# A change to a kernel

A Trainium2 kernel in raw Bass. Each change is traced through the code before it is run; then its result is given, and at the end why.

## The inputs

From the reference program:

~~~python
D_MODEL = 1024
BATCH = 1
SEQ = 512
DEPTH = 1
DEC_BATCH = 8
DEC_SEQ = 4
PAST_LEN = 2048
PAGE_SIZE = 128
MIX_WIDTH = D_MODEL
GROUP_WIDTH = MIX_WIDTH // 4
CONV_W = 4
MOBA_HEADS = 4
MOBA_DH = GROUP_WIDTH // MOBA_HEADS
MOBA_BLOCK = 256
MOBA_TOPK = 3
MOBA_QBLOCK = 128
SSM_HEADS = 4
SSM_HEADDIM = GROUP_WIDTH // SSM_HEADS
SSM_GROUPS = 2
SSM_DSTATE = 128
SSM_CHUNK = 128
SSM_CONV_DIM = GROUP_WIDTH + 2 * SSM_GROUPS * SSM_DSTATE
HGRN_HEADS = 4
HGRN_DK = GROUP_WIDTH // HGRN_HEADS
HGRN_DV = GROUP_WIDTH // HGRN_HEADS
GDN_HEADS = 4
GDN_DK = GROUP_WIDTH // GDN_HEADS
GDN_DV = GROUP_WIDTH // GDN_HEADS
GDN_CONV_DIM = 3 * GROUP_WIDTH
LIN_CHUNK = 64
N_MEM = 256
X_HEADS = 4
X_DH = D_MODEL // X_HEADS
FFN_HIDDEN = -(-8 * D_MODEL // (3 * 256)) * 256
IN_COLS = sum(IN_SIZES)
kernel_name = 'hybrid_moba_ssd_hgrn2_gdn_decoder_step'
~~~

The reference program's inputs, by name, type and shape:

~~~text
x_prompt: float32 [1, 512, 1024]
x_sample: float32 [8, 4, 1024]
mem_prompt: float32 [1, 256, 1024]
cache_moba_k: float32 [1, 160, 128, 4, 64]
cache_moba_v: float32 [1, 160, 128, 4, 64]
page_table: int32 [8, 16]
cache_mem_k: float32 [1, 8, 256, 4, 256]
cache_mem_v: float32 [1, 8, 256, 4, 256]
state_ssm_conv: float32 [1, 8, 3, 768]
state_ssm: float32 [1, 8, 4, 64, 128]
state_hgrn: float32 [1, 8, 4, 64, 64]
state_gdn_conv: float32 [1, 8, 3, 768]
state_gdn: float32 [1, 8, 4, 64, 64]
n_mix_pre: float32 [1, 1024]
n_mix_post: float32 [1, 1024]
w_in: float32 [1, 1024, 3852]
w_out: float32 [1, 1024, 1024]
ssm_conv_w: float32 [1, 4, 768]
ssm_conv_b: float32 [1, 768]
ssm_dt_bias: float32 [1, 4]
ssm_a_log: float32 [1, 4]
ssm_d: float32 [1, 4]
ssm_norm: float32 [1, 256]
hgrn_lb_raw: float32 [1, 256]
hgrn_norm: float32 [1, 64]
gdn_conv_w: float32 [1, 4, 768]
gdn_a_log: float32 [1, 4]
gdn_dt_bias: float32 [1, 4]
gdn_norm: float32 [1, 64]
n_x_pre: float32 [1, 1024]
n_x_post: float32 [1, 1024]
mem_norm: float32 [1, 1024]
w_xq: float32 [1, 1024, 1024]
w_xkv: float32 [1, 1024, 2048]
w_xo: float32 [1, 1024, 1024]
n_f_pre: float32 [1, 1024]
n_f_post: float32 [1, 1024]
w_gu: float32 [1, 1024, 5632]
w_down: float32 [1, 2816, 1024]
~~~

## The kernel

This version passes the check below. Parts that the changes do not touch are left out, as marked.

~~~python
from contextlib import ExitStack
import concourse.bass as bass
from concourse import mybir
F32 = mybir.dt.float32
F32R = mybir.dt.float32r
I32 = mybir.dt.int32
ALU = mybir.AluOpType
ACT = mybir.ActivationFunctionType
AXX = mybir.AxisListType.X
P = 128
D = 1024
KD = D // P
SEQ = 512
NB, TS = 8, 4
NS = NB * TS
T = SEQ + NS
HT = T // 2
GW = D // 4
H = 4
DH = GW // H
PAGE, NPAGE = 128, 16
MOBA_BLOCK = 256
NBLK = PAGE * NPAGE // MOBA_BLOCK
PAST = PAGE * NPAGE
# ... lines 25 to 30 left out
SCALE = DH ** -0.5
XSCALE = XDH ** -0.5
SLOPE = [2.0 ** (-8.0 * (h + 1) / H) for h in range(H)]
C_MQ, C_MK, C_MV, C_Z, C_XBC, C_HQ, C_HF, C_HI, C_HG, C_GQKV, C_GZ = 0, 2, 4, 6, 8, 14, 16, 18, 20, 22, 28
# ... lines 35 to 37 left out
TILES = [(i * P, P, 7) for i in range(SEQ // P)] + [(SEQ, NS, 2)]
# ... lines 39 to 42 left out
def build(nc, a, o):
# ... lines 44 to 47 left out
    def S(name):
        if name not in sems:
            sems[name] = ctx.enter_context(nc.semaphore(name))
        return sems[name]
    with ctx:
        def sb(name, shape, dt=F32):
            return ctx.enter_context(nc.sbuf_tensor(name, shape, dt))
        def sb2(name, shape):
            at = (nc.sbuf_base + 31) // 32 * 32
            return sb(name, shape), nc.alloc_sbuf_tensor_at(name + "_parts", shape, F32R, offset=at)
        XT = sb("XT", [P, KD, T])
        XN, XN_R = sb2("XN", [P, KD * T])
        OM, OM_R = sb2("OM", [P, KD, T])
        PROJ, PROJ_R = sb2("PROJ", [P, NPROJ * T])
        NW, NH, WSZ = 3, 3, 8 * P
        W = sb("W", [P, NW * WSZ])
# ... lines 64 to 70 stand in the diff
        PTAB = sb("PTAB", [1, P], I32)
        PS = [ctx.enter_context(nc.psum_tensor(f"PS{i}", [P, 2, 512], F32)) for i in range(4)]
        def bank(i):
            return PS[i // 2][:, i % 2, :]
        def pair(i):
            return PS[i][:, :, 0:HT]
        def carve(buf, at, *shape):
            n = 1
            for s in shape:
                n *= s
            v = buf[:, at:at + n]
            if len(shape) == 2:
                v = v.rearrange("p (a b) -> p a b", b=shape[1])
            elif len(shape) == 3:
                v = v.rearrange("p (a b c) -> p a b c", b=shape[1], c=shape[2])
            return v
        class Carver:
            def __init__(self, buf, at=0, size=None):
                self.buf, self.at = buf, at
            def __call__(self, *shape):
                v = carve(self.buf, self.at, *shape)
                n = 1
                for s in shape:
                    n *= s
                self.at += n
                assert self.at <= self.buf.shape[1], (self.at, self.buf.shape)
                return v
        proj = PROJ[:, :].rearrange("p (c t) -> p c t", t=T)
        xn = XN[:, :].rearrange("p (c t) -> p c t", t=T)
        c = Carver(CN)
# ... lines 101 to 114 left out
        sm = Carver(SM, NROWS)
# ... lines 116 to 146 left out
        def raw_chunk(n):
            return W[:, n % NW * WSZ:n % NW * WSZ + chunks[n][1] * chunks[n][2]]
        def load_chunks(eng, n0, n1):
            for n in range(n0, n1):
                src, nk, ncol, _, _ = chunks[n]
# ... lines 152 to 156 left out
        def split_hi(s, upto, end=None):
            for n in range(parts_made["hi"], min(upto, len(chunks) if end is None else end)):
                _, nk, ncol, _, _ = chunks[n]
                s.wait_ge(S(f"weights_in{n % NW}"), 16 * (n // NW + 1))
                if n >= NH:
                    s.wait_ge(S(chunks[n - NH][3]), chunks[n - NH][4])
                nc.scalar.activation(W_HI[:, n % NH, 0:nk * ncol], raw_chunk(n), ACT.Copy)\
                    .then_inc(S("weights_hi"), 1)
                parts_made["hi"] = n + 1
        def split_lo(g, upto):
            for n in range(parts_made["lo"], min(upto, len(chunks))):
                _, nk, ncol, _, _ = chunks[n]
                g.wait_ge(S("weights_hi"), n + 1)
                nc.gpsimd.tensor_tensor(W_LO[:, n % NH, 0:nk * ncol], raw_chunk(n),
                                        W_HI[:, n % NH, 0:nk * ncol].bitcast(F32), ALU.subtract).then_inc(S("weights_split"), 1)
                parts_made["lo"] = n + 1
        def weights(pe, n):
            _, nk, ncol, _, _ = chunks[n]
            pe.wait_ge(S("weights_split"), n + 1)
            return [b[:, n % NH, 0:nk * ncol].rearrange("p (k n) -> p k n", n=ncol) for b in (W_HI, W_LO)]
# ... lines 177 to 182 left out
        def tr(out, in_, k):
            return nc.tensor.transpose(out, in_, ident[0:k, 0:k])
# ... lines 185 to 187 left out
        def link(ins, e="v"):
            links[e] += 1
            ins.then_inc(S(chain_name[e]), 1)
            chain_eng[e].wait_ge(S(chain_name[e]), links[e])
        def after(eng, name):
            eng.wait_ge(S("stage_ended"), 3 * (STAGES.index(name) + 1))
        V, A, G = nc.vector, nc.scalar, nc.gpsimd
        cumtok = sm(NT, 8)
        rsq = sb("RSQ", [P, T])
        mp_dist = rsq[:, 0:SEQ]
# ... lines 198 to 207 left out
        rows_t = SC[0:H, 4 * T:8 * T].rearrange("p (c t) -> p c t", t=T)
        rows_d = OM[0:H, 2:4, :]
        rawc = carve(SC, 0, 4, T)
        cw_in = carve(SC, 16 * T, 12, 27)
        cw_out = OM[0:27, 0:3, :].rearrange("p a b -> p (a b)")[:, 0:12 * P]
        m = Carver(SC)
        kvs = m(2 * GW)
        kvtok = m(4, 2 * GW)
        mp_s = m(4, SEQ)
        mp_pt = OM[:, 2:4, 0:SEQ]
# ... lines 218 to 224 stand in the diff
        ms_kown = m(2, NS)
        ms_gate = m(8)
        ms_gt = m(8, 8)
        ms_eq = m(8, 8)
# ... lines 229 to 234 stand in the diff
        ms_qp = m(2, NB, 32)
        ms_o = ms_qp.rearrange("p a b c -> p a (b c)")
        ms_vown = m(2 * P)
        ms_pown = m(P)
        ms_rowtmp = sm(NS)
        mr = sm(1)
        tr_ = sm(1)
        g8 = sm(NB)
        cr = sm(1)
        ltm = sm(8, 8)
        xc = proj[:, C_XBC:C_XBC + 6, :]
# ... lines 246 to 248 left out
        m = Carver(SC, NS)
# ... lines 250 to 258 left out
        s_g = carve(SC, 8528, 2 * P), carve(SC, 8528 + 2 * P, 2 * P)
        s_h0 = carve(XN, 4 * T, NB, 2, P)
        s_dec = sm(2, NB)
        m = Carver(SC)
        h_b = proj[:, C_HF:C_HF + 2, :]
# ... lines 264 to 269 left out
        m = Carver(SC)
# ... lines 271 to 282 left out
        g_norm = XN[0:H, 1216:1216 + T], SC[0:H, 8528:8528 + T]
        m = Carver(XN, 4 * T)
# ... lines 285 to 289 left out
        memt = carve(SC, 0, KD, MEM)
        memn = carve(SC, KD * MEM, KD, MEM)
# ... lines 292 to 295 left out
        m = Carver(SC)
        cx_s = m(4, MEM)
        cx_pt = m(2, 2, SEQ)
# ... lines 299 to 302 left out
        cx_o = carve(SC, 0, 2, D)
        cx_qp = carve(XN, 0, KD, NB, 32)
        cx_slots = [carve(PROJ, 6 * D + KD * T, 2 * D), carve(PROJ, 8 * D + KD * T, 2 * D), carve(SC, 9200 - 2 * D, 2 * D),
# ... lines 306 to 309 left out
        f_g = carve(SC, 14 * T, 2, T)
# ... lines 311 to 314 left out
        def pages_sem(n):
            return S(f"pages{n % NPG}_in"), 64 * (n // NPG + 1)
        def load_pages(eng, quarters):
            for n in quarters:
# ... lines 319 to 322 left out
                m_ = n - NPG
                if 0 <= m_ < 32:
                    eng.wait_ge(S("satt_turned"), 2 * m_ + 2)
                elif m_ >= 32:
# ... lines 327 to 329 left out
                for i in range(4):
                    eng.dma_start(pages[:, n % NPG, i, :],
# ... lines 332 to 334 left out
        def _(sp):
            def ld(dst, src, name):
                sp.dma_start(dst, src).then_inc(S(name), 16)
# ... lines 338 to 366 left out
            load_pages(sp, [n for n in range(NPG) if issuer(n) == "sync"])
            sp.dma_start(s_h0, a["state_ssm"][0].rearrange("b (c e) q n -> (e q) b c n", e=2)).then_inc(S("state_in"), 16)
            sp.wait_ge(S("kv_out"), NT)
            for kv in range(2):
                for i in range(4):
                    ld(o["moba_kp" if kv == 0 else "moba_vp"][0, 0].rearrange("s h d -> s (h d)")[i * P:(i + 1) * P, :],
                       kvtok[:, i, kv * GW:(kv + 1) * GW], "moba_kv_out")
                ld(o["moba_ks" if kv == 0 else "moba_vs"][0].rearrange("b t h d -> (b t) (h d)"),
                   kvs[0:NS, kv * GW:(kv + 1) * GW], "moba_kv_out")
            load_pages(sp, [n for n in range(NPG, 64) if issuer(n) == "sync"])
# ... lines 377 to 447 left out
        def g_prompt_table(g):
# ... lines 449 to 452 left out
            fill(mp_dist, [[-1, SEQ]], 384, 1, ALU.is_ge, NEG).then_inc(S("mp_table"), 1)
        def g_moba_tables(g):
# ... lines 455 to 469 left out
            G.tensor_copy(ms_bias[:, PAST:PAST + NS], ms_bias[:, PAST:PAST + NS].bitcast(I32)).then_inc(S("ms_tables"), 1)
        def tt(out, x, y, op):
            return V.tensor_tensor(out, x, y, op)
        def bc(ap, shape):
            return ap.to_broadcast(shape)
# ... lines 475 to 494 left out
        def root_scalar(s, n):
            SUMS["s"] += 1
            s.wait_ge(S("norm_sum"), SUMS["s"])
            A.activation(rsq[:, 0:n].rearrange("p (j t) -> p j t", j=2), PS[0][:, :, 0:n // 2], ACT.Sqrt,
                         bias=eps, scale=1.0 / D).then_inc(S("norm_root"), 1)
        def scale_vector(v, src, n, gain, dst, add=None, parts=None):
# ... lines 501 to 503 left out
            for k in range(KD):
# ... lines 505 to 509 left out
                else:
                    link(last)
                    tt(add[:, k, :], add[:, k, :], dst[:, k, :], ALU.add).then_inc(S("residual"), 1)
# ... lines 513 to 521 left out
        INPUTS = {
# ... lines 523 to 530 left out
        def part_hi(s, name, k):
            x, hi, _ = INPUTS[name]
# ... lines 533 to 535 left out
        def part_lo(v, name, k):
            x, hi, lo = INPUTS[name]
            v.wait_ge(S("part_hi"), IN_BEFORE[name] + k + 1)
            tt(lo(k), x(k), hi(k).bitcast(F32), ALU.subtract).then_inc(S("part_lo"), 1)
# ... lines 540 to 545 left out
        def operand(name, k, cols):
            _, hi, lo = INPUTS[name]
# ... lines 548 to 593 left out
        def gemm_scalar(s, name, ntile, dst):
            def even(i):
                A.activation(halves(dst(i)), pair(i % 4), ACT.Copy).then_inc(S("gemm_out_s"), 1)
            gemm_loop_scalar(s, name, ntile, even)
        def gemm_vector(v, name, ntile, dst):
            for i in range(1, ntile, 2):
                v.wait_ge(S("gemm_mm"), GEMM_MM[name] + i + 1)
                V.tensor_copy(halves(dst(i)), pair(i % 4)).then_inc(S("gemm_out_v"), 1)
# ... lines 602 to 613 left out
        def params_tensor(pe):
            pe.wait_ge(S("params_in"), 16 * 34)
            tr(bank(2)[:, 0:NROWS], rows_in[0:NROWS, :], NROWS).then_inc(S("turned"), 1)
# ... lines 617 to 632 left out
        def params_scalar(s):
            s.wait_ge(S("turned"), 11)
            scopy(ups[:, :, :, 0:3], bank(4)[:, 0:288].rearrange("p (c b w) -> p c b w", b=NB, w=3)).then_inc(S("turned_out_s"), 1)
# ... lines 636 to 643 left out
        def scopy(o_, i_):
            return A.activation(o_, i_, ACT.Copy)
# ... lines 646 to 685 left out
        def kv_tensor(pe):
            for i, (t0, w, _) in enumerate(TILES):
                for k in range(4):
                    last = tr(bank(i)[0:w, k * P:(k + 1) * P], proj[:, C_MK + k, t0:t0 + w], P)
                last.then_inc(S("kv_turned"), 1)
        def kv_vector(v):
            for i, (t0, w, _) in enumerate(TILES):
                v.wait_ge(S("kv_turned"), i + 1)
                dst = kvtok[:, i, :] if i < 4 else kvs[0:NS, :]
                V.tensor_copy(dst, bank(i)[0:w, :]).then_inc(S("kv_out"), 1)
        def mp_scores(pe, j):
# ... lines 697 to 699 left out
            r = slice((h % 2) * 64, (h % 2) * 64 + 64)
            nk = (i + 1) * P
            mm(bank(j % 2)[:, 0:nk], proj[r, C_MQ + h // 2, i * P:(i + 1) * P], proj[r, C_MK + h // 2, 0:nk], True, True)\
                .then_inc(S("att_scores"), 1)
        def mp_turn(pe, j):
# ... lines 705 to 708 left out
            for k in range(i + 1):
                last = tr(bank(2 + j % 2)[:, k * P:(k + 1) * P], mp_s[:, j % 4, k * P:(k + 1) * P], P)
            last.then_inc(S("att_turned"), 1)
        def mp_pv(pe, j):
# ... lines 713 to 716 left out
            for k in range(i + 1):
                last = mm(bank(4)[(h % 2) * 64:(h % 2) * 64 + 64, (h // 2) * P:(h // 2 + 1) * P],
                          kvtok[:, k, GW + h * DH:GW + (h + 1) * DH], mp_pt[:, j % 2, k * P:(k + 1) * P], k == 0, k == i)
# ... lines 720 to 736 left out
        def moba_prompt_vector(v):
# ... lines 738 to 741 left out
            def first_(j):
# ... lines 743 to 747 left out
                V.scalar_tensor_tensor(mp_s[:, j % 4, 0:nk], bank(j % 2)[:, 0:nk], SCALE / SLOPE[h], mp_dist[:, SEQ - nk:SEQ],
                                       ALU.mult, ALU.add).then_inc(S("mp_biased"), 1)
                v.wait_ge(S("mp_biased"), j + 1)
                link(V.tensor_reduce(mp_stat[:, 0, j:j + 1], mp_s[:, j % 4, 0:nk], AXX, ALU.max, negate=True))
                V.tensor_scalar(mp_stat[:, 0, j:j + 1], mp_stat[:, 0, j:j + 1], SLOPE[h], None, ALU.mult).then_inc(S("att_max"), 1)
            def second(j):
                nk = (j // H + 1) * P
                v.wait_ge(S("att_exp"), j + 1)
                link(V.reciprocal(mp_stat[:, 2, j:j + 1], mp_stat[:, 1, j:j + 1]))
# ... lines 757 to 774 left out
        def moba_prompt_scalar(s):
            yield
            s.wait_ge(S("conv_states_out"), 16 * 4)
            def ex(j):
                nk = (j // H + 1) * P
                s.wait_ge(S("att_max"), j + 1)
                A.activation(mp_s[:, j % 4, 0:nk], mp_s[:, j % 4, 0:nk], ACT.Exp, bias=mp_stat[:, 0, j:j + 1], scale=SLOPE[j % H],
                             accum_out=mp_stat[:, 1, j:j + 1]).then_inc(S("att_exp"), 1)
# ... lines 783 to 794 left out
        def moba_sample_tensor(pe):
            def turn(j):
# ... lines 797 to 801 left out
                for i in range(4):
                    last = tr(bank(5 + j % 2)[:, i * P:(i + 1) * P], pages[:, n % NPG, i, c_ * P:(c_ + 1) * P], P)
                last.then_inc(S("satt_turned"), 1)
            def score(j):
# ... lines 806 to 808 left out
                if j % 16 == 0:
                    pe.wait_ge(S("ms_scores_out"), j // 16 + 1)
# ... lines 811 to 823 left out
                    turn(j)
                yield
            for _ in range(4):
                yield
            pe.wait_ge(S("satt_exp"), 1)
            for i in range(4):
                if i >= 2:
                    pe.wait_ge(S("satt_pt_out"), i - 1)
                for k in range(4):
                    last = tr(bank(5 + i % 2)[:, k * P:(k + 1) * P], ms_s[:, (4 * i + k) * P:(4 * i + k + 1) * P], P)
# ... lines 834 to 840 stand in the diff
                mm(bank(7)[:, e * GW:(e + 1) * GW], ms_pown[0:NS, :], ms_vown[0:NS, :], e == 0, False)
            for n in range(32, 64):
                pg, e = divmod(n - 32, 2)
                pe.wait_ge(*pages_sem(n))
                for g_ in range(4):
                    r = slice(32 * g_, 32 * g_ + 32)
                    last = mm(bank(7)[r, e * GW:(e + 1) * GW], st_all[:, pg, r], pages[:, n % NPG, g_, :], False, pg == NPAGE - 1)
                last.then_inc(S("ms_values_used"), 1)
                yield
            yield
            pe.wait_ge(S("satt_o"), 1)
            pe.wait_ge(S("g_beta"), 6)
            pick = ident.rearrange("p (g e h t) -> p g e h t", e=2, h=H, t=TS)
            for e in range(2):
                for c_ in range(2):
                    for h2 in range(2):
                        last = mm(bank(5)[h2 * 64:h2 * 64 + 64, c_ * NS:(c_ + 1) * NS].rearrange("p (g e t) -> p g e t", e=2, t=TS)[:, :, e, :],
                                  ms_o[:, e, (2 * c_ + h2) * DH:(2 * c_ + h2 + 1) * DH], pick[:, :, e, 2 * c_ + h2, :], True, True)
            last.then_inc(S("satt_pv"), 1)
            yield
            yield
        def moba_rows_vector(v):
            v.wait_ge(S("ms_tables"), 1)
# ... lines 864 to 878 stand in the diff
            for h2 in range(2):
# ... lines 880 to 886 stand in the diff
            for e in range(2):
                last = V.tensor_copy(ms_qp.rearrange("p c (g e) r -> p c g e r", e=2)[:, :, :, e, 16 * e:16 * e + 16],
                                     ms_q.rearrange("p c (g e r) -> p c g e r", e=2, r=16)[:, :, :, e, :])
# ... lines 890 to 901 stand in the diff
            link(tt(ms_eq, gm, gn, ALU.is_equal))
            link(tt(ms_eq, ms_eq, ltm, ALU.mult))
# ... lines 904 to 932 stand in the diff
                    s.wait_ge(S("satt_turned"), j + 1)
                    if j >= 2:
                        s.wait_ge(S("satt_scored"), j - 1)
                    scopy(ms_kt[j % 2], bank(5 + j % 2)).then_inc(S("keys_turned_s"), 1)
                if j >= 2 and (j - 2) % 16 == 15:
                    s.wait_ge(S("satt_scored"), j - 1)
                    q = (j - 2) // 16
                    scopy(ms_s[:, q * 512:(q + 1) * 512], bank(7)).then_inc(S("ms_scores_out"), 1)
                yield
# ... lines 942 to 948 stand in the diff
                scopy(st_all[:, 4 * i:4 * i + 4, :], bank(5 + i % 2).rearrange("p (n k) -> p n k", k=P)).then_inc(S("satt_pt_out"), 1)
                yield
            s.wait_ge(S("satt_pt"), 5)
            scopy(ms_pown[0:NS, :], bank(5)[0:NS, 0:P]).then_inc(S("satt_pt_out"), 1)
            yield
            for _ in range(32 + 3):
                yield
        def rows_vector(v):
            v.wait_ge(S("consts"), 2)
            e, u, d = rows_t[:, 0:2, :], rows_t[:, 2:4, :], rows_d
# ... lines 959 to 969 left out
            link(V.reciprocal(rows[:, 2, :], rows[:, 2, :]))
# ... lines 971 to 980 left out
            link(V.reciprocal(d, d))
# ... lines 982 to 991 left out
        def rows_scalar(s):
            s.wait_ge(S("raw_mm"), 1)
            A.activation(halves(rows[:, 2, :]), PS[3][32:32 + H, :, 0:HT], ACT.Exp, scale=-1.0).then_inc(S("raw_out_s"), 1)
            A.activation(head4[0:H, 4:5], head4[0:H, 0:1], ACT.Exp)
            A.activation(head4[0:H, 6:7], head4[0:H, 2:3], ACT.Exp).then_inc(S("weights_and_rates"), 1)
            yield
            s.wait_ge(S("rows_abs"), 1)
            A.activation(rows_t[:, 0:2, :], rows_t[:, 0:2, :], ACT.Exp, scale=-1.0).then_inc(S("rows_exp"), 1)
# ... lines 1000 to 1010 left out
        def rows_turn_tensor(pe):
# ... lines 1012 to 1015 left out
            for i, (t0, w, _) in enumerate(TILES):
                for m_, kind in enumerate((1, 3)):
                    last = tr(bank(6)[0:w, i * 8 + 4 * m_:i * 8 + 4 * m_ + 4], rows[:, kind, t0:t0 + w], H)
            last.then_inc(S("rows_turned"), 1)
            for c_ in range(12):
                last = tr(bank(c_ // 4)[0:27, (c_ % 4) * P:(c_ % 4 + 1) * P], cw_in[:, c_, :], P)
# ... lines 1022 to 1056 left out
        def unit_scalar(s):
# ... lines 1058 to 1066 left out
            for x in range(2):
                s.wait_ge(S("g_sum"), x + 1)
                for j in range(2):
                    last = A.activation(half(g_norm[x], j), two(5)[j][0:H, :], ACT.Ln, bias=eps[0:H, :])
# ... lines 1071 to 1076 left out
            for x in range(2):
                last = A.activation(g_norm[x], g_norm[x], ACT.Exp, scale=-0.5)
            last.then_inc(S("g_root"), 1)
            yield
            for _ in range(12):
                yield
        def unit_vector(v):
            for _ in range(5):
                yield
            for n in range(6):
# ... lines 1087 to 1089 left out
                for j in range(2):
                    if kind == 0:
                        last = V.scalar_tensor_tensor(half(gq[:, hp, :], j), half(gq[:, hp, :], j), SCALE, two(5)[j], ALU.mult, ALU.mult)
                    elif kind == 1:
# ... lines 1094 to 1100 left out
        def conv_vector(v, c_):
            m_, k = divmod(c_, 6)
            wrow = R_SCW if m_ == 0 else R_GCW
            src, dst = rawc[:, c_ % 4, :], proj[:, (C_XBC if m_ == 0 else C_GQKV) + k, :]
            win_ = ups[:, c_, :, :]
            link(V.tensor_copy(win_[:, :, 3:7], src[:, SEQ:T].rearrange("p (b t) -> p b t", t=TS)))
            V.tensor_copy(cw_in[:, c_, 0:3], src[:, SEQ - 3:SEQ])
            V.tensor_copy(cw_in[:, c_, 3:27].rearrange("p (b w) -> p b w", w=3), win_[:, :, 4:7])
            ds_ = dst[:, SEQ:T].rearrange("p (b t) -> p b t", t=TS)
            wt = [par(wrow + 6 * j + k) for j in range(4)]
            b_ = par(R_SCB + k) if m_ == 0 else 0.0
            V.tensor_scalar(dst[:, 0:SEQ], src[:, 0:SEQ], wt[3], b_, ALU.mult, ALU.add)
# ... lines 1113 to 1135 left out
        def ssm_tensor(pe):
            def pre(i):
                t0, w, _ = TILES[i]
                sl = slice(t0, t0 + w)
# ... lines 1140 to 1221 left out
        def ssm_vector(v):
            def prep_decays(i):
                t0, w, _ = TILES[i]
# ... lines 1225 to 1227 left out
            def prep_products(i):
                t0, w, _ = TILES[i]
                sl = slice(t0, t0 + w)
# ... lines 1231 to 1242 left out
                tt(xd3, tok[0:w, 0:256].rearrange("p (h d) -> p h d", d=DH),
                   bc(dl[0:w, :].rearrange("p (h o) -> p h o", o=1), (w, H, DH)), ALU.mult).then_inc(S("ssm_ready"), 1)
            v.wait_ge(S("moba_kv_out"), 16 * 10)
# ... lines 1246 to 1255 left out
            for i, (t0, w, _) in enumerate(TILES):
                sl = slice(t0, t0 + w)
# ... lines 1258 to 1272 left out
                V.tensor_copy(OM[:, 2:4, sl], bank(1 + q2)[:, 0:2 * w].rearrange("p (c l) -> p c l", l=w)).then_inc(S("ssm_y_out"), 1)
# ... lines 1274 to 1282 left out
                else:
                    tt(s_bm[0:NS].rearrange("p b g n -> p b (g n)"), bc(s_tok[q2][0:NS, 256:512].rearrange("p (o n) -> p o n", o=1), (NS, NB, 256)),
                       bc(ind[0:NS].rearrange("p (b o) -> p b o", o=1), (NS, NB, 256)), ALU.mult).then_inc(S("ssm_bm"), 1)
# ... lines 1286 to 1311 left out
        def ssm_scalar(s):
            def decays(i):
# ... lines 1314 to 1321 left out
                A.activation(M, M, ACT.Exp).then_inc(S("ssm_exp"), 1)
            for c_ in range(2):
                A.activation(proj[:, C_Z + c_, :], proj[:, C_Z + c_, :], ACT.Silu).then_inc(S("ssm_gate"), 1)
# ... lines 1325 to 1329 left out
            for i in range(NT):
# ... lines 1331 to 1334 left out
                else:
                    yield
                    s.wait_ge(S("ssm_final"), 1)
                    A.activation(s_dec, bank(2)[:, 0:16].rearrange("p (c b) -> p c b", b=NB), ACT.Exp).then_inc(S("ssm_dec_exp"), 1)
# ... lines 1339 to 1341 left out
            A.activation(halves(rsq[:, :]), pair(0), ACT.Sqrt, bias=eps, scale=1.0 / GW).then_inc(S("tail_root"), 1)
# ... lines 1343 to 1358 left out
        def tail_prep_scalar(s, run, b2, e1):
            A.activation(e1, b2, ACT.Exp).then_inc(S("tail_eb"), 1)
# ... lines 1361 to 1364 left out
            A.activation(e1, e1, ACT.Exp).then_inc(S("tail_ebd"), 1)
# ... lines 1366 to 1369 left out
        def tail_tensor(pe, run, att, kd, qe, vT, kbg, N):
            gdn = kbg is not None
            def turn(i):
                t0, w, _ = TILES[i]
                sl = slice(t0, t0 + w)
# ... lines 1375 to 1384 left out
            for i, (t0, w, _) in enumerate(TILES):
                sl = slice(t0, t0 + w)
# ... lines 1387 to 1448 left out
        def tail_vector(v, run, gdn, vT, qe, c_out, c_gate, rnorm):
            for i, (t0, w, _) in enumerate(TILES):
                sl = slice(t0, t0 + w)
# ... lines 1452 to 1455 left out
                if gdn and sample:
                    v.wait_ge(S("tail_w"), i)
                    tt(t_rt, vT[:, :, sl], bank(1)[:, 0:2 * w].rearrange("p (c l) -> p c l", l=w), ALU.subtract).then_inc(S("tail_rt"), 1)
# ... lines 1459 to 1518 left out
        def tail_scalar(s, run, qe, c_gate):
            s.wait_ge(S("tail_sum"), run + 2)
            for k in range(2):
                A.activation(halves(qe[:, k, :]), pair(k), ACT.Sqrt, bias=eps, scale=1.0 / DH).then_inc(S("tail_root"), 1)
# ... lines 1523 to 1527 left out
        def gate_scalar(s):
# ... lines 1529 to 1531 left out
            A.activation(h_d, h_d, ACT.Ln, bias=ones[:, 0:1]).then_inc(S("h_ln"), 1)
        def gate_vector(v, step):
# ... lines 1534 to 1541 left out
            else:
                link(V.tensor_scalar(h_k, h_k, 1.0, None, ALU.add))
                V.reciprocal(h_k, h_k).then_inc(S("h_k"), 1)
        def hgrn_vector(v):
# ... lines 1546 to 1548 left out
            for (lo, hi), nt, w, nl in lv_groups():
                def decays(j, n):
# ... lines 1551 to 1556 left out
                    tt(right(h_d), right(h_b), mid, ALU.subtract).then_inc(S("h_diff"), 1)
# ... lines 1558 to 1568 left out
                for j in range(nl):
# ... lines 1570 to 1574 left out
                    for i in range(nt):
                        v.wait_ge(S("h_lv_mm"), m_ + 1)
                        src = bank(m_ % 4)[0:w, 0:nm * w].rearrange("p (h l) -> p h l", l=w)
                        if j == 0:
                            tt(h_store(i, w), src, bc(level, (w, nm, w)), ALU.mult).then_inc(S("h_lv_out"), 1)
                        else:
                            v.wait_ge(S("h_lv_out"), m_ - nt + 1)
                            V.copy_predicated(h_store(i, w), bc(level, (w, nm, w)).bitcast(I32), src).then_inc(S("h_lv_out"), 1)
# ... lines 1583 to 1598 left out
        def hgrn_tensor(pe):
            pe.wait_ge(S("h_k"), 1)
            m_, n = 0, 0
            for (lo, hi), nt, w, nl in lv_groups():
                for j in range(nl):
                    if j:
                        pe.wait_ge(S("h_qk"), n + 1)
                    for i in range(nt):
# ... lines 1607 to 1609 left out
                        for n_ in range(4 if w == P else 2):
                            t_ = 2 * (i // 2) + n_ // 2 if w == P else 0
                            sl = slice(lo + t_ * w, lo + (t_ + 1) * w)
# ... lines 1613 to 1629 left out
        def hgrn_scalar(s):
            n = 0
            for (lo, hi), nt, w, nl in lv_groups():
                for j in range(nl):
                    if j + 1 < nl:
                        s.wait_ge(S("h_diff"), n + 1)
                        A.activation(h_d[:, :, lo:hi], h_d[:, :, lo:hi], ACT.Exp).then_inc(S("h_dec"), 1)
# ... lines 1637 to 1652 left out
        def gdn_vector(v):
# ... lines 1654 to 1669 left out
            for nt, i0, w, nl in ((4, 0, P, 7), (1, 4, NS, 2)):
                id3 = bc(ident[0:w, 0:w].rearrange("p (o l) -> p o l", o=1), (w, H, w))
                b3 = lambda q_: bank(q_)[0:w, 0:H * w].rearrange("p (h l) -> p h l", l=w)
                for j in range(1, nl + 1):
# ... lines 1674 to 1681 left out
                    for i in range(nt):
                        if j == 1:
# ... lines 1684 to 1686 left out
                            tt(gtile(g_T, i0 + i, w), id3, b3(i), ALU.subtract).then_inc(S("g_tn"), 1)
                        else:
# ... lines 1689 to 1692 left out
                            tt(gtile(g_N, i0 + i, w), gtile(g_N, i0 + i, w), b3(b_ + 1), ALU.subtract).then_inc(S("g_tn"), 1)
# ... lines 1694 to 1702 left out
        def gdn_scalar(s):
            for c_ in range(2):
                A.activation(proj[:, C_GZ + c_, :], proj[:, C_GZ + c_, :], ACT.Silu)
            for i, (t0, w, _) in enumerate(TILES):
                s.wait_ge(S("g_m"), i + 1)
                ex = hl(g_p1[:, i % 4, :], w)
                A.activation(ex, ex, ACT.Exp).then_inc(S("g_exp"), 1)
# ... lines 1710 to 1727 left out
        def gdn_tensor(pe):
            for i, (t0, w, _) in enumerate(TILES):
                sl = slice(t0, t0 + w)
# ... lines 1731 to 1824 left out
        def mem_scalar(s):
# ... lines 1826 to 1829 left out
            for n in range(8):
# ... lines 1831 to 1833 left out
                scopy(mkv[:, 0, n * 256:(n + 1) * 256], bank((2 * n) % 4)[:, 0:256]).then_inc(S("kvm_out_s"), 1)
# ... lines 1835 to 1867 left out
        def cross_prompt_vector(v):
# ... lines 1869 to 1876 left out
            def out_(h):
                v.wait_ge(S("att_pv"), 16 + h + 1)
                for ft in range(2):
                    V.tensor_copy(OM[:, 2 * h + ft, 0:SEQ], bank(4 + ft)).then_inc(S("att_out"), 1)
# ... lines 1881 to 1888 left out
        def cross_prompt_scalar(s):
            def ex(j):
# ... lines 1891 to 1893 left out
                A.activation(cx_s[:, j % 4, :], bank(j % 4)[:, 0:MEM], ACT.Exp, bias=cx_stat[:, 0, j:j + 1], scale=XSCALE,
                             accum_out=cx_stat[:, 1, j:j + 1]).then_inc(S("att_exp"), 1)
            ex(0)
            for j in range(16):
# ... lines 1898 to 1903 left out
                scopy(cx_pt[:, h % 2, :, i * P:(i + 1) * P], bank(6 + j % 2)[:, 0:2 * P].rearrange("p (k t) -> p k t", t=P))\
                    .then_inc(S("att_pt"), 1)
        def cross_sample_tensor(pe):
            def turn(q):
# ... lines 1908 to 1912 left out
                for kk in range(2):
                    for i in range(2):
                        last = tr(bank(q % 4)[:, (2 * kk + i) * P:(2 * kk + i + 1) * P],
                                  cx_slot(b)[:, i * D + (2 * x + kk) * P:i * D + (2 * x + kk + 1) * P], P)
                last.then_inc(S("satt_turned"), 1)
            def score(q):
                b, h = divmod(q, 4)
                pe.wait_ge(S("keys_turned_s" if q % 2 == 0 else "keys_turned_v"), (64 if q % 2 == 0 else 0) + q // 2 + 1)
                r = slice(32 * (b // 2), 32 * (b // 2) + 32)
# ... lines 1922 to 1934 left out
            for i in range(2):
                last = tr(bank(1)[:, i * P:(i + 1) * P], cx_ss[:, i * P:(i + 1) * P], P)
            last.then_inc(S("satt_pt"), 1)
            pe.wait_ge(S("satt_pt_out"), 5 + 1)
            for b in range(NB):
                pe.wait_ge(S(f"cx_ring{(8 + b) % 4}_in"), 16 * ((8 + b) // 4 + 1))
                r = slice(32 * (b // 2), 32 * (b // 2) + 32)
# ... lines 1942 to 1946 left out
            pick = ident.rearrange("p (g e h t) -> p g e h t", e=2, h=H, t=TS)
            for e in range(2):
                pe.wait_ge(S("satt_o" if e == 0 else "satt_exp"), 2 if e == 0 else 3)
                for k in range(KD):
                    last = mm(bank(0)[:, k * NS:(k + 1) * NS].rearrange("p (g e t) -> p g e t", e=2, t=TS)[:, :, e, :],
                              cx_o[:, e, k * P:(k + 1) * P], pick[:, :, e, k // 2, :], True, True)
            last.then_inc(S("satt_pv"), 1)
        def cross_sample_vector(v):
# ... lines 1955 to 1960 left out
            link(V.tensor_reduce(cx_stat[:, 0, 0:1], bank(4)[:, 0:MEM], AXX, ALU.max, negate=True))
            V.tensor_scalar(cx_stat[:, 0, 0:1], cx_stat[:, 0, 0:1], XSCALE, None, ALU.mult).then_inc(S("satt_max"), 1)
            v.wait_ge(S("satt_exp"), 1 + 1)
            link(V.reciprocal(cx_stat[:, 2, 0:1], cx_stat[:, 1, 0:1]))
            V.tensor_scalar(cx_ss, cx_ss, cx_stat[:, 2, 0:1], None, ALU.mult).then_inc(S("satt_probs"), 1)
            v.wait_ge(S("satt_pt"), 5 + 1)
            V.tensor_copy(cx_pts, bank(1)[:, 0:256].rearrange("p (i r) -> p i r", r=P)).then_inc(S("satt_pt_out"), 1)
            v.wait_ge(S("satt_pv"), 1 + NB)
            V.tensor_copy(cx_o[:, 0, :].rearrange("p (j n) -> p j n", j=2), PS[1][:, :, :]).then_inc(S("satt_o"), 1)
            v.wait_ge(S("satt_pv"), 1 + NB + 1)
            V.tensor_copy(OM[:, :, SEQ:T], bank(0)[:, 0:KD * NS].rearrange("p (k t) -> p k t", t=NS))
        def cross_sample_scalar(s):
            for q in range(0, 32, 2):
# ... lines 1974 to 1976 left out
                scopy(cx_kt[:, q % 4, :], bank(q % 4)).then_inc(S("keys_turned_s"), 1)
            s.wait_ge(S("satt_max"), 1 + 1)
            A.activation(cx_ss, bank(4)[:, 0:MEM], ACT.Exp, bias=cx_stat[:, 0, 0:1], scale=XSCALE,
                         accum_out=cx_stat[:, 1, 0:1]).then_inc(S("satt_exp"), 1)
            s.wait_ge(S("satt_pv"), 1 + NB)
            link(scopy(cx_o[:, 1, 0:512], bank(5)), "s")
            scopy(cx_o[:, 1, 512:1024], bank(6)).then_inc(S("satt_exp"), 1)
        def ff_tensor(pe):
            for t in range(KF):
                for gu in range(2):
# ... lines 1987 to 1990 left out
                    for k in range(KD):
                        if job == 0:
                            pe.wait_ge(S("part_lo"), IN_BEFORE["wgu"] + k + 1)
                        for j in range(2):
                            last = mm3(PS[job % 4][:, j, 0:HT], (wh[:, k, :], wl[:, k, :]),
                                       operand("wgu", k, slice(j * HT, (j + 1) * HT)), k == 0, k == KD - 1)
                    last.then_inc(S("ff_mm"), 1)
        def ff_scalar(s):
            for t in range(KF):
# ... lines 2000 to 2003 left out
                split_hi(s, first["wgu"] + 2 * t + 1 + NH)
# ... lines 2005 to 2007 left out
                split_hi(s, first["wgu"] + 2 * t + 2 + NH)
# ... lines 2009 to 2018 left out
        def result_tensor(pe):
            for job in range(10):
                i, hf = divmod(job, 2)
                t0, w, _ = TILES[i]
                if job >= 8:
                    pe.wait_ge(S("turned_out_v" if job % 2 == 0 else "turned_out_s"), (6 if job % 2 == 0 else 5) + 1)
                for k in range(4):
                    last = tr(bank(job % 8)[0:w, k * P:(k + 1) * P], XT[:, 4 * hf + k, t0:t0 + w], P)
# ... lines 2027 to 2038 left out
                f()
            eng.drain().then_inc(S("stage_ended"), 1)
        def mixer_lane(eng, prompt, ssm, hgrn):
            yield from prompt
            eng.drain().then_inc(S("stage_ended"), 1)
            yield
            after(eng, "moba_prompt")
            yield from ssm
            eng.drain().then_inc(S("stage_ended"), 1)
            yield
# ... lines 2049 to 2057 stand in the diff
                next(steps[lane])
            for lane in "mpu":
                assert next(steps[lane], None) is None
        xq_dst = lambda i: xq[:, i, :]
        nsq = carve(SC, 0, KD, T)
        @block.tensor
        def _(pe):
            stage(pe, "inputs", lambda: inputs_tensor(pe))
            stage(pe, "win", lambda: norm_tensor(pe, OM, T), lambda: params_tensor(pe), lambda: win_tensor(pe))
            stage(pe, "moba_prompt", lambda: lanes(mixer_lane(pe, moba_prompt_tensor(pe), ssm_tensor(pe), hgrn_tensor(pe)), moba_sample_tensor(pe), unit_tensor(pe)))
# ... lines 2068 to 2086 left out
        def _(v):
# ... lines 2088 to 2112 left out
        def _(s):
            stage(s, "inputs", lambda: inputs_evac("s", s, scopy, "turned_out_s", 1))
            stage(s, "win", lambda: squares_scalar(s, XT, OM), lambda: root_scalar(s, T),
                  lambda: small_hi(s), lambda: params_scalar(s), lambda: split_hi(s, 1),
                  lambda: parts_scalar(s, "win"), lambda: split_hi(s, NH), lambda: win_scalar(s))
# ... lines 2118 to 2139 left out
            stage(s, "result", lambda: result_evac(s, scopy, "turned_out_s", 1))
        @block.gpsimd
        def _(g):
            def st(dst, src, name):
                g.dma_start(dst, src).then_inc(S(name), 16)
# ... lines 2145 to 2154 left out
            load_pages(g, [n for n in range(NPG) if issuer(n) == "gpsimd"])
            g_moba_tables(g)
            load_pages(g, [n for n in range(NPG, 64) if issuer(n) == "gpsimd"])
            for run, n_ in enumerate(("hgrn", "gdn")):
# ... lines 2159 to 2162 left out
                split_lo(g, first["wkv"] + NH if run == 0 else first["wout"] + NH)
# ... lines 2164 to 2168 left out
            split_lo(g, first["wxo"] + NH)
            after(g, "wout")
            link(G.memset(cx_qp, 0.0), "g")
            for k in range(KD):
                for e in range(2):
                    at = 16 * e + 4 * (k // 2)
                    last = G.tensor_copy(cx_qp[:, k, :, at:at + TS].rearrange("p (g e) t -> p g e t", e=2)[:, :, e, :],
                                         xq[:, k, SEQ:T].rearrange("p (g e t) -> p g e t", e=2, t=TS)[:, :, e, :])
# ... lines 2177 to 2185 left out
            g.wait_ge(S("moba_kv_out"), 16 * 10)
# ... lines 2187 to 2221 left out
~~~

## The check

Each version is built for the chip and then run in the instruction-level simulator with its race detector on. The run must end, and the outputs must be finite and agree with the reference within bounds. A version can fail by a data race, a semaphore race, a deadlock, NaN or inf, wrong values, a read of memory that it has not written, or a refusal by the build. The simulator fills memory that was never written with NaN and refuses most reads of bytes that still belong to an earlier tile. The race detector takes semaphore waits and drains, with what follows from them, as order. Queue order serves between TensorE's matmuls and transposes, except in the row-tile case below; on another engine it does not order a compute instruction's write after an earlier compute instruction's read, whatever the distance. It also counts as data races, when nothing orders them, two engines on one PSUM bank and 32-partition quadrant, reads included; two matmuls from different row tiles of one tiling mode into one bank and quadrant; and two Pool instructions in which different Q7 cores both read or both write the same 16 partitions, the cores being counted from each operand's start partition. A wait on an engine's compute instruction covers its earlier compute instructions. Most reads of SBUF or PSUM bytes last written under another tensor's name are refused, padding included.

## Change 1, to the kernel above

~~~diff
--- before.py
+++ after.py
@@ -64,7 +64,7 @@
         at_hi = (nc.sbuf_base + 31) // 32 * 32
         W_HI = sb("W_HI", [P, NH, WSZ], F32R)
         W_LO = sb("W_LO", [P, NH, WSZ], F32R)
-        WS = nc.alloc_sbuf_tensor_at("W_scratch", [P, 2 * NH * WSZ + NS], F32, offset=at_hi)
+        WS = nc.alloc_sbuf_tensor_at("W_scratch", [P, 2 * NH * WSZ], F32, offset=at_hi)
         SC, SC_R = sb2("SC", [P, 9200])
         CN = sb("CN", [P, 2900])
         SM = sb("SM", [P, 400])
@@ -218,7 +218,7 @@
         mp_stat = m(3, 16)
         NPG = 4
         pages = carve(WS, 0, NPG, 4, 2 * P)
-        ms_s = carve(WS, NPG * 4 * 2 * P, PAST + NS)
+        ms_s = carve(WS, NPG * 4 * 2 * P, PAST)
         ms_bias = carve(XN, 0, PAST + NS)
         m = Carver(SC, 8048)
         ms_q = m(2, P)
@@ -229,6 +229,11 @@
         ms_rank = m(8)
         ms_sel = m(8)
         ms_stat = m(4)
+        m = Carver(SC, 9080)
+        ms_own = m(NS)
+        ms_top = m(8)
+        ms_shift = m(8)
+        ms_sums = m(9)
         st_all = carve(PROJ, 0, NPAGE, P)
         ms_kt = [carve(PROJ, 4 * T + 512 * i, 512) for i in range(2)]
         m = Carver(W, 4 * T)
@@ -834,7 +839,7 @@
                 last.then_inc(S("satt_pt"), 1)
                 yield
             pe.wait_ge(S("satt_pt_out"), 3)
-            tr(bank(5)[0:NS, 0:P], ms_s[:, PAST:PAST + NS], P).then_inc(S("satt_pt"), 1)
+            tr(bank(5)[0:NS, 0:P], ms_own, P).then_inc(S("satt_pt"), 1)
             yield
             pe.wait_ge(S("satt_pt_out"), 5)
             for e in range(2):
@@ -864,15 +869,15 @@
             sg = ms_grp
             link(V.reduce_sum(mr, sg[:, 32:64], AXX))
             link(V.reduce_sum(tr_, sg[:, 64:96], AXX))
-            link(V.tensor_scalar(ms_bias[:, 0:PAST + NS], ms_bias[:, 0:PAST + NS], tr_, None, ALU.subtract))
             own = ms_bias[:, PAST:PAST + NS]
             ok = ms_rowtmp
-            link(V.tensor_scalar(ok, own, 0.0, None, ALU.is_le))
+            link(V.tensor_scalar(ok, own, tr_, None, ALU.is_le))
             link(tt(ok.rearrange("p (b t) -> p b t", t=TS), ok.rearrange("p (b t) -> p b t", t=TS),
                     bc(g8.rearrange("p (b t) -> p b t", t=1), (P, NB, TS)), ALU.mult))
             link(V.tensor_scalar(ok, ok, -1.0, -NEG, ALU.add, ALU.mult))
-            link(V.tensor_scalar(ms_bias[:, 0:PAST + NS], ms_bias[:, 0:PAST + NS], mr, None, ALU.mult))
-            link(tt(own, own, ok, ALU.add))
+            link(V.scalar_tensor_tensor(ok, own, mr, ok, ALU.mult, ALU.add))
+            v.wait_ge(S("ms_scores_out"), 1)
+            link(tt(ms_own, ms_own, ok, ALU.add))
         def moba_queries_vector(v):
             link(V.memset(ms_q, 0.0))
             link(V.memset(ms_qp, 0.0))
@@ -880,7 +885,7 @@
                 for c_ in range(2):
                     r = slice(h2 * 64, h2 * 64 + 64)
                     dst = ms_q[r, c_, :].rearrange("p (b g t) -> p b g t", g=4, t=TS)[:, :, 2 * c_ + h2, :]
-                    last = V.tensor_copy(dst, proj[r, C_MQ + c_, SEQ:T].rearrange("p (b t) -> p b t", t=TS))
+                    last = V.tensor_scalar(dst, proj[r, C_MQ + c_, SEQ:T].rearrange("p (b t) -> p b t", t=TS), SCALE, None, ALU.mult)
             link(last)
             V.tensor_copy(ms_kown, proj[:, C_MK:C_MK + 2, SEQ:T])
             V.tensor_copy(ms_vown[0:NS, :], kvs[0:NS, GW:2 * GW])
@@ -890,12 +895,20 @@
             last.then_inc(S("ms_q"), 1)
         def moba_sample_vector(v):
             yield
-            for _ in range(66):
-                yield
-            moba_rows_vector(v)
-            v.wait_ge(S("ms_scores_out"), 5)
-            s3 = ms_s[:, 0:PAST].rearrange("p (n k) -> p n k", k=MOBA_BLOCK)
-            link(V.tensor_reduce(ms_gate, s3, AXX, ALU.add))
+            s3 = ms_s.rearrange("p (n k) -> p n k", k=MOBA_BLOCK)
+            for j in range(69):
+                q, x = (j - 3) // 16 - 1, (j - 3) % 16
+                if j == 8:
+                    moba_rows_vector(v)
+                if q >= 0 and x == 0:
+                    v.wait_ge(S("ms_scores_out"), q + 2)
+                    link(V.tensor_reduce(ms_gate[:, 2 * q:2 * q + 2], s3[:, 2 * q:2 * q + 2, :], AXX, ALU.add))
+                elif q >= 0 and x == 1:
+                    sl = slice(q * 512, (q + 1) * 512)
+                    link(V.scalar_tensor_tensor(ms_s[:, sl], ms_bias[:, sl], mr, ms_s[:, sl], ALU.mult, ALU.add))
+                elif q >= 0 and x == 2:
+                    link(V.tensor_reduce(ms_top[:, 2 * q:2 * q + 2], s3[:, 2 * q:2 * q + 2, :], AXX, ALU.max))
+                yield
             gm = bc(ms_gate.rearrange("p (o m) -> p o m", o=1), (P, 8, 8))
             gn = bc(ms_gate.rearrange("p (n o) -> p n o", o=1), (P, 8, 8))
             link(tt(ms_gt, gm, gn, ALU.is_gt))
@@ -904,29 +917,28 @@
             link(tt(ms_gt, ms_gt, ms_eq, ALU.add))
             link(V.tensor_reduce(ms_rank, ms_gt, AXX, ALU.add))
             link(V.tensor_scalar(ms_sel, ms_rank, 2.5, NEG, ALU.is_gt, ALU.mult))
-            yield
-            link(V.scalar_tensor_tensor(ms_s[:, :], ms_s[:, :], SCALE, ms_bias[:, :], ALU.mult, ALU.add))
-            yield
-            link(tt(s3, s3, bc(ms_sel.rearrange("p (n o) -> p n o", o=1), (P, 8, MOBA_BLOCK)), ALU.add))
-            yield
-            V.tensor_reduce(ms_stat[:, 0:1], ms_s[:, :], AXX, ALU.max, negate=True).then_inc(S("satt_max"), 1)
+            link(tt(ms_top, ms_top, ms_sel, ALU.add))
+            link(V.tensor_reduce(ms_stat[:, 0:1], ms_top, AXX, ALU.max))
+            link(V.tensor_reduce(ms_stat[:, 1:2], ms_own, AXX, ALU.max))
+            link(V.tensor_reduce(ms_stat[:, 2:3], ms_stat[:, 0:2], AXX, ALU.max, negate=True))
+            V.tensor_scalar(ms_shift, ms_sel, ms_stat[:, 2:3], None, ALU.add).then_inc(S("satt_max"), 1)
             yield
             for _ in range(5 + 32):
                 yield
             v.wait_ge(S("satt_exp"), 1)
-            link(V.reciprocal(ms_stat[:, 2:3], ms_stat[:, 1:2]))
+            link(V.tensor_reduce(ms_stat[:, 0:1], ms_sums, AXX, ALU.add))
+            link(V.reciprocal(ms_stat[:, 3:4], ms_stat[:, 0:1]))
             v.wait_ge(S("ms_values_used"), 32)
-            link(V.tensor_scalar(ms_o[:, 0, :], bank(7)[:, 0:GW], ms_stat[:, 2:3], None, ALU.mult))
-            V.tensor_scalar(ms_o[:, 1, :], bank(7)[:, GW:2 * GW], ms_stat[:, 2:3], None, ALU.mult).then_inc(S("satt_o"), 1)
+            link(V.tensor_scalar(ms_o[:, 0, :], bank(7)[:, 0:GW], ms_stat[:, 3:4], None, ALU.mult))
+            V.tensor_scalar(ms_o[:, 1, :], bank(7)[:, GW:2 * GW], ms_stat[:, 3:4], None, ALU.mult).then_inc(S("satt_o"), 1)
             yield
             yield
             v.wait_ge(S("satt_pv"), 1)
             V.tensor_copy(OM[:, 0:2, SEQ:T], bank(5)[:, 0:2 * NS].rearrange("p (c t) -> p c t", t=NS))
             yield
         def moba_sample_scalar(s):
-            s.wait_ge(S("moba_kv_out"), 16 * 10)
             s.wait_ge(S("satt_rows"), 1)
-            scopy(ms_s[:, PAST:PAST + NS], bank(7)[:, 0:NS]).then_inc(S("ms_scores_out"), 1)
+            scopy(ms_own, bank(7)[:, 0:NS]).then_inc(S("ms_scores_out"), 1)
             yield
             for j in range(66):
                 if j < 64:
@@ -942,7 +954,10 @@
             for _ in range(3):
                 yield
             s.wait_ge(S("satt_max"), 1)
-            A.activation(ms_s[:, :], ms_s[:, :], ACT.Exp, bias=ms_stat[:, 0:1], accum_out=ms_stat[:, 1:2]).then_inc(S("satt_exp"), 1)
+            for n in range(8):
+                sl = slice(n * MOBA_BLOCK, (n + 1) * MOBA_BLOCK)
+                A.activation(ms_s[:, sl], ms_s[:, sl], ACT.Exp, bias=ms_shift[:, n:n + 1], accum_out=ms_sums[:, n:n + 1])
+            A.activation(ms_own, ms_own, ACT.Exp, bias=ms_stat[:, 2:3], accum_out=ms_sums[:, 8:9]).then_inc(S("satt_exp"), 1)
             yield
             for i in range(4):
                 s.wait_ge(S("satt_pt"), i + 1)
@@ -2049,9 +2064,9 @@
             after(eng, "ssm")
             yield from hgrn
         LANES = "m".join(["", "ppppp"] + ["pp", "pp", "ppp", "pp"] * 4 + ["ppp", "pppp"]
-                         + ["ppp"] * 3 + ["pp"] * 5 + ["p"] * 9 + ["pp"] * 3
-                         + ["pp"] * 2 + ["ppu"] * 6 + ["pu"] * 3
-                         + ["ppu", "ppu"] + ["pu"] * 3 + ["u"] * 3 + ["p", "p", "p", ""]) + "m"
+                         + ["ppp"] * 3 + ["pp"] * 5 + ["p"] * 12
+                         + ["p"] * 2 + ["pu"] * 9
+                         + ["ppu"] * 6 + ["pu"] * 2 + ["pp", "p", "p", "p"]) + "m"
         def lanes(main, pages_, unit):
             steps = {"m": main, "p": pages_, "u": unit}
             for lane in LANES:
~~~

### Trace

1. The hunks in order.
 - `WS` and `ms_s` lose their last NS=32 columns.
 - A new carver at SC 9080 gives `ms_own`, `ms_top`, `ms_shift` and `ms_sums`.
 - The PE transposes `ms_own` into bank 5.
 - `moba_rows_vector` drops the subtraction of `tr_` and the multiply by `mr` over the whole bias, and waits on `ms_scores_out` 1.
 - `ms_q` is scaled by SCALE when it is copied.
 - `moba_sample_vector` does gates, bias and maxima per 512-column quarter inside a 69-trip loop. The softmax shift goes through `ms_shift`, and the reciprocal moves to `ms_stat[:, 3:4]`.
 - `moba_sample_scalar` drops its wait on `moba_kv_out` and evacuates into `ms_own`. Its exponential is split into 8 blocks plus the own part.
 - `LANES`, the order in which the generators are advanced, is rewritten.

2. Space. `WS` has 2*3*1024 = 6144 columns. `pages` takes 4*4*256 = 4096, and `ms_s` runs 4096..6144, an exact fit. The new carver runs 9080, 9112, 9120, 9128, 9137, below 9200. The carver at 8048 goes 256 → 8304, 64 → 8368, 8 → 8376, 64 → 8440, 64 → 8504, 8+8+4 → 8524. `s_g` covers 8528..9040, `g_norm[1]` ends at 8528+544 = 9072, and `cw_in` ends at 8704+324 = 9028. None of these printed views reaches 9080. The other SC views are left out.

3. Are the new columns written before they are read? `ms_own` comes whole from `scopy(ms_own, bank(7)[:, 0:NS])`, and the vector adds `ok` after `v.wait_ge(S("ms_scores_out"), 1)`. `ms_top` is filled by q=0..3 at x=2. `ms_shift` is written before `satt_max`, on which the scalar waits. `ms_sums` columns 0..7 come from the loop and column 8 from the last activation, whose `satt_exp` covers the earlier ones. Closed.

4. Quarter loop. q=(j-3)//16-1 and x=(j-3)%16. At j=8, q=-1 and only the row tables run. At j=19, q=0 waits for `ms_scores_out` 2; the scalar issues that at j=17, since (17-2)%16=15. At j=35 the wait is for 3, issued at j=33. At j=67, q=3 waits for 5, issued at j=65. The bias add for q=3 falls at j=68, and its maximum at j=69, which `range(69)` does not reach.

5. Correction to step 4: with j=67, (67-3)=64, 64//16-1=3 and 64%16=0, so x=0 is at 67, x=1 at 68 and x=2 at 69. The loop ends at j=68. For q=0, j=19 gives 16//16-1=0 and x=0, j=20 gives x=1, j=21 gives x=2. So `ms_top[:, 0:2]`, `[:, 2:4]` and `[:, 4:6]` are written, while `ms_top[:, 6:8]` is never written by the loop. The claim in step 3 that q=3 fills `ms_top` is therefore wrong.

6. Does anything else write `ms_top[:, 6:8]`? The next use is `link(tt(ms_top, ms_top, ms_sel, ALU.add))`, over all 8 columns. These are SC columns 9118 and 9119. No printed code writes them under this or another view first: `kvs`, `kvtok` and `mp_s` end at 4608, `rawc` at 2176, `rows_t` at 4352 and `cw_in` at 9028. The `memt`, `cx_*` and `f_g` views belong to later stages. So the add reads bytes that no printed line has written, and the simulator has NaN there. Hidden SC views could reach 9118, in which case stale values would enter the maximum instead.

7. Check of the trip arithmetic against the lane layout. The old vector code had 66 yields and three more before `satt_max`. The new loop has 69, so the count of segments is kept: 1+69+1+37+2+1 = 111 yields. The last trip is j=68 whatever the lane order, so step 6 stands.

8. Lane counts. The old string has p = 5+36+7+9+10+9+6+4+12+3+4+3+3 = 111. The new one has 5+36+7+9+10+12+2+9+12+2+5 = 109. The u count is 17 in both (6+3+2+3+3 and 9+6+2), and the m count is 63 in both. `assert next(steps[lane], None) is None` advances a generator once more and cannot fail on a bare `yield`, so each p generator is advanced 110 times.

9. What does the vector lose? Its 109th and 110th yields follow `satt_o`. The segment ending in yield 111 holds `v.wait_ge(S("satt_pv"), 1)` and `V.tensor_copy(OM[:, 0:2, SEQ:T], ...)`, and it is never emitted. The scalar's last segments are bare yields. The PE's `satt_pv` segment ends at its second-last yield, so it is issued if its total is 111; part of that generator is left out. OM columns 512..543 of chunks 0 and 1 then keep old contents, such as the squares from `squares_scalar(s, XT, OM)`. These are finite and wrong for the mixer output.

10. Removed `moba_kv_out` wait. The SP DMAs read `kvtok` and `kvs`, SC 0..2560. `ssm_vector` still waits for 160. Whether `ssm_scalar` writes those columns before depending on that vector work is in left-out lines, so no race can be shown.

11. Bias algebra. Dropping `tr_` shifts each row by a constant, which softmax cancels, and `own <= tr_` replaces `own - tr_ <= 0`. The gates are summed before the bias is added, with SCALE positive, so ranks are kept. `ms_bias` is last read at j=68, in segment 70, before the first u step, so `g_norm[0]` at XN 1216 does not overtake it: the scalar waits on `satt_max` first. Closed.

12. Effect of step 6. The read happens in segment 71 of the vector lane, long before the missing OM copy can matter, and on every schedule. What lies there enters the add over all of `ms_top` and, through it, the maximum. Is it certain that those bytes are unwritten?

13. Re-run of the condition for the last quarter: `elif q >= 0 and x == 2` needs (j-3)%16=2 with q=3, so j-3=66 and j=69. `range(69)` stops at 68, which confirms it.

14. Weighing. Two independent faults hold on every schedule: the last pair of `ms_top` is never produced, and the sample copy into OM is never emitted. The first is met earlier. It is a read of SC columns 9118..9119 that no printed line writes, so the forecast is a read of never-written memory. Wrong values from the lost OM copy follow if hidden code had filled those columns.

Verdict before the run: it reads memory that it has not written, or goes out of bounds (chance of passing: 2 in 100).

### Result

The version read memory that it had not written, or went out of bounds.

~~~text
RuntimeError: Attempt to read data for sbuf tensor SC (id: 17) accessed memory that's partially uninitialized
~~~

## Trying a fix

Steps 5 and 6 found it: `SC` in the message holds `ms_top`, and columns 9118..9119 lack the j=69 maximum. A repair must write them before the add. Step 9's lost OM copy is mended too: 109 `p` steps plus the assert make 110, and the copy needs 111.

~~~diff
--- before.py
+++ after.py
@@ -910,4 +910,5 @@
                     link(V.tensor_reduce(ms_top[:, 2 * q:2 * q + 2], s3[:, 2 * q:2 * q + 2, :], AXX, ALU.max))
                 yield
+            link(V.tensor_reduce(ms_top[:, 6:8], s3[:, 6:8, :], AXX, ALU.max))
             gm = bc(ms_gate.rearrange("p (o m) -> p o m", o=1), (P, 8, 8))
             gn = bc(ms_gate.rearrange("p (n o) -> p n o", o=1), (P, 8, 8))
@@ -2067,5 +2068,5 @@
                          + ["ppp"] * 3 + ["pp"] * 5 + ["p"] * 12
                          + ["p"] * 2 + ["pu"] * 9
-                         + ["ppu"] * 6 + ["pu"] * 2 + ["pp", "p", "p", "p"]) + "m"
+                         + ["ppu"] * 6 + ["pu"] * 2 + ["pp", "p", "p", "ppp"]) + "m"
         def lanes(main, pages_, unit):
             steps = {"m": main, "p": pages_, "u": unit}
~~~

The last maximum follows the linked bias add of j=68 and precedes the add over all of `ms_top`, in segment 71, so `satt_max` keeps its place. The lanes now hold 111 `p`, 17 `u` and 63 `m`; `satt_pv` is segment 110 and the copy 111, after every `u`. Left-out main-lane lines could still clash with the shifted order over a bank or SC columns, or race now that the scalar's `moba_kv_out` wait is gone. Those remain the main risk. Chance of passing: 77 in 100.

The patched version passed the check.

The run confirms that the two edits together satisfy the check; the patched version was not run on a chip. The patch cures both faults, and no run tested the `LANES` edit alone. That `satt_pv` is in segment 110 rests partly on left-out lines. The last maximum gives up its own trip and shares segment 71 with the ranking. The index arithmetic could be mended instead: phases starting one trip earlier would end at j=68.

## Why change 1 failed

The deciding rule is loop arithmetic from the code, together with the check's refusal of unwritten reads: each phase of the last quarter needs a trip inside the range or a place after the loop, as the patch gives the last maximum. Before the change one `V.tensor_reduce` over the whole of `ms_s` followed the loop, so no phase could fall off its end.

The second fault has its own rule: a generator emits only the segments that the schedule string and the closing assert reach, and 111 `p` letters used to reach the sample copy.

A chip would take whatever bytes lie in those columns into the maximum and so into `ms_shift`. A large leftover can spoil the softmax, and the true maxima of blocks 6 and 7 are missing in any case. Not run.

The trace in hindsight. The forecast was right. Step 5 decided it, and step 13 repeats the count.

Step 3 is false where it says "`ms_top` is filled by q=0..3 at x=2"; only q=0..2 get there, as step 5 admits. Step 5's "Correction to step 4" corrects nothing there, since step 4 already put the maximum at j=69; the error was step 3's.

The second fault, steps 8 and 9, recounts. The patched version has 111 p, so it lacks this fault. Its effect alone was not run.

Steps 2, 6, 9 and 10 leaned on left-out lines. Step 2 is false where it says "The other SC views are left out": several are printed, and `carve(SC, 9200 - 2 * D, 2 * D)` in `cx_slots` covers 7152..9200, the new columns included; step 6 sets the `cx_*` views aside as later stages. The message names only `SC`, not the columns; together with the pass of the version that writes columns 9118 and 9119, it settles step 6's doubt about hidden writers.

To carry over. When a block of work is spread over phases of a fixed-length trip loop, compute the trip of the last phase of the last chunk and compare it with the range end. When generators are advanced by a hand-written schedule string, count its letters against the yields, because `assert next(...) is None` also accepts a bare `yield`.
